# A change to a kernel

A Trainium2 kernel in Tile. Each change is traced through the code before it is run; then its result is given, and at the end why.

## The inputs

From the reference program:

~~~python
D_MODEL = 1024
BATCH = 1
SEQ = 512
DEPTH = 2
GRID_W = 64
CTX_LEN = 256
HEAD_DIM = 64
NA_HEADS = 6
NA_WIN_R = 8
NA_WIN_C = 16
SG_GROUPS = 4
SG_CHUNK = 128
GQA_Q_HEADS = 6
GQA_KV_HEADS = 2
Q_BLOCK = 128
ROPE_THETA = 10000.0
D_A = NA_HEADS * HEAD_DIM
D_B = SG_GROUPS * HEAD_DIM
D_C = GQA_Q_HEADS * HEAD_DIM
D_MIX = D_A + D_B + D_C
D_KV_C = GQA_KV_HEADS * HEAD_DIM
IN_SIZES = (D_A, D_A, D_A, 2 * D_B, D_C, D_KV_C, D_KV_C)
D_IN = 3 * D_A + 2 * D_B + D_C + 2 * D_KV_C
D_FF = int(math.ceil(8 * D_MODEL / 3 / 256)) * 256
N_MOD = 6
ALPHA = (2 * DEPTH) ** 0.25
BETA = (8 * DEPTH) ** -0.25
LN_EPS = 1e-6
kernel_name = "hybrid_na_sgmlp_gqa_deepnorm_prefix"
_drawn_inputs = setup_inputs
def setup_inputs(seed: int = 0) -> dict:
    key = jax.random.key(seed)
    ks = jax.random.split(key, 24)
    n = jax.random.normal
    f = jnp.float32
    return {
        "x": n(ks[0], (BATCH, SEQ, D_MODEL), f),
        "c": n(ks[1], (BATCH, D_MODEL), f),
        "ctx": n(ks[2], (BATCH, CTX_LEN, D_MODEL), f),
        "c_ctx": n(ks[3], (D_MODEL,), f),
        "w_mod": n(ks[4], (DEPTH, D_MODEL, N_MOD * D_MODEL), f) * (0.5 * D_MODEL ** -0.5),
        "b_mod": n(ks[5], (DEPTH, N_MOD * D_MODEL), f) * 0.02,
        "w_in": n(ks[6], (DEPTH, D_MODEL, D_IN), f) * D_MODEL ** -0.5,
        "rpb": n(ks[7], (DEPTH, NA_HEADS, 2 * NA_WIN_R - 1, 2 * NA_WIN_C - 1), f) * 0.02,
        "w_s": n(ks[8], (DEPTH, SG_GROUPS, SG_CHUNK, SG_CHUNK), f) * SG_CHUNK ** -0.5,
        "b_s": n(ks[9], (DEPTH, SG_GROUPS, SG_CHUNK), f) * 0.02,
        "g_sgu": 1.0 + 0.02 * n(ks[10], (DEPTH, D_B), f),
        "g_q": 1.0 + 0.02 * n(ks[11], (DEPTH, HEAD_DIM), f),
        "g_k": 1.0 + 0.02 * n(ks[12], (DEPTH, HEAD_DIM), f),
        "g_out": 1.0 + 0.02 * n(ks[13], (DEPTH, D_MIX), f),
        "w_o": n(ks[14], (DEPTH, D_MIX, D_MODEL), f) * (D_MIX ** -0.5 * BETA),
        "ln1_g": 1.0 + 0.02 * n(ks[15], (DEPTH, D_MODEL), f),
        "ln1_b": 0.02 * n(ks[16], (DEPTH, D_MODEL), f),
        "w_ffn_in": n(ks[17], (DEPTH, D_MODEL, 2 * D_FF), f) * D_MODEL ** -0.5,
        "w_ffn_out": n(ks[18], (DEPTH, D_FF, D_MODEL), f) * (D_FF ** -0.5 * BETA),
        "ln2_g": 1.0 + 0.02 * n(ks[19], (DEPTH, D_MODEL), f),
        "ln2_b": 0.02 * n(ks[20], (DEPTH, D_MODEL), f),
    }
def setup_inputs(seed=0):
    import zlib
    import numpy as np
    out = dict(_drawn_inputs(seed))
    spreads = {}
    factors = {'b_mod': 3.26, 'rpb': 8.0, 'b_s': 8.0, 'g_sgu': 8.0, 'g_q': 8.0, 'g_k': 8.0, 'g_out': 8.0}
    for name, (base, spread) in spreads.items():
        noise = np.random.default_rng([zlib.crc32(name.encode()), seed]).standard_normal(out[name].shape)
        drawn = base * np.exp(spread * noise) if base else spread * noise
        out[name] = jnp.asarray(drawn.astype(out[name].dtype))
    for name, factor in factors.items():
        out[name] = (out[name] * factor).astype(out[name].dtype)
    return out
~~~

## The kernel

This version passes the check below. Parts that the changes do not touch are left out, as marked.

~~~python
import heapq
from contextlib import ExitStack
import numpy as np
import concourse.bass as bass
import concourse.tile as tile
from concourse import mybir
from concourse._compat import with_exitstack
from concourse.masks import make_identity
F32 = mybir.dt.float32
F32R = mybir.dt.float32r
AF = mybir.ActivationFunctionType
ALU = mybir.AluOpType
AX = mybir.AxisListType
PSUM = bass.MemoryType.PSUM
DRAM = bass.MemoryType.DRAM
P = 128
D = 1024
KC = D // P
SEQ = 512
CTX = 256
TOK = SEQ + CTX
NT = TOK // P
NL = SEQ // P
ROWS = 8
COLS = 64
HD = 64
NH = 6
DFF = 2816
NFF = DFF // P
DEPTH = 2
ALPHA = (2 * DEPTH) ** 0.25
EPS = 1e-6
BIG = 1e30
WIN = 256
SPAN = 48 * ROWS
DCP = 63
QA, KA, VA, ZU, ZV, QC, KCOL, VC = 0, 384, 768, 1152, 1408, 1664, 2048, 2176
def head_perm():
    d = np.arange(HD).reshape(2, 2, 16)
    return d.transpose(1, 0, 2).reshape(-1)
# ... lines 41 to 57 left out
N_IN_PIECES = 9
def rope_tables():
    t = np.arange(SEQ)
    f = np.float32
    inv = (1.0 / (f(10000.0) ** (np.arange(16, dtype=f) / f(16)))).astype(f)
    row = (t // COLS).astype(f)
    col = (t % COLS).astype(f)
    ang = np.stack([row[:, None] * inv, col[:, None] * inv], axis=1).astype(f)
    cos = np.cos(ang.astype(np.float64)).astype(f).reshape(SEQ, 32)
    sin = np.sin(ang.astype(np.float64)).astype(f).reshape(SEQ, 32)
    c2 = np.concatenate([cos, cos], axis=1).reshape(NL, P, HD).transpose(1, 0, 2)
    s2 = np.concatenate([sin, -sin], axis=1).reshape(NL, P, HD).transpose(1, 0, 2)
    return np.ascontiguousarray(c2), np.ascontiguousarray(s2)
def window_masks():
    m = np.zeros((3, P, WIN), np.float32)
    for v, (cq0, ck0) in enumerate(((48, 32), (16, 8), (0, 0))):
        cq = cq0 + np.arange(P) // ROWS
        ck = ck0 + np.arange(WIN) // ROWS
        cs = np.clip(cq - 8, 0, COLS - 16)
        ok = (ck[None, :] >= cs[:, None]) & (ck[None, :] < cs[:, None] + 16)
        m[v] = np.where(ok, 0.0, BIG)
    return np.ascontiguousarray(m.transpose(1, 0, 2))
def lay_out(i):
    a = {k: np.asarray(v) for k, v in i.items()}
    L = DEPTH
# ... lines 83 to 113 left out
def bcast_rows(ap, n):
    return bass.AP(tensor=ap.tensor, offset=ap.offset, ap=[[0, P], [1, n]])
class Sched:
    def __init__(self):
        self.t, self.heap, self.n, self.inside, self.polls = 0.0, [], 0, False, []
    def at(self, when, fn):
        heapq.heappush(self.heap, (when, self.n, fn))
        self.n += 1
    def spawn(self, gen, delay=0.0):
        def step():
            d = next(gen, None)
            if d is not None:
                self.at(self.t + d, step)
        self.at(self.t + delay, step)
    def flush(self):
        if self.inside:
            return
        self.inside = True
        for p in self.polls:
            p()
        while self.heap and self.heap[0][0] <= self.t:
            heapq.heappop(self.heap)[2]()
        self.inside = False
    def tick(self, d):
        self.t += d
        self.flush()
    def wait(self, ready):
        while not ready():
            assert self.heap
            self.t = max(self.t, self.heap[0][0])
            self.flush()
    def drain(self):
        self.wait(lambda: not self.heap)
@with_exitstack
def tile_backbone(ctx: ExitStack, tc: tile.TileContext, io, out):
    nc = tc.nc
    ctx.enter_context(tc.manual_schedule())
    sd = Sched()
    def pool(es, name, bufs=1, side=None, space=None):
        kw = dict(name=name, bufs=bufs)
        if side:
            kw["side"] = side
        if space is not None:
            kw["space"] = space
        if space != DRAM:
            kw["reuse_waits"] = "tile"
        return es.enter_context(tc.tile_pool(**kw))
    base = pool(ctx, "base")
    small = pool(ctx, "small", 6)
    dram = pool(ctx, "dram", 1, space=DRAM)
    rawp = pool(ctx, "rawp", 2)
    wap = pool(ctx, "wap", 1)
    ident = base.tile([P, P], F32, name="ident")
    make_identity(nc, ident)
    identr = base.tile([P, P], F32R, name="identr")
    nc.vector.tensor_copy(out=identr, in_=ident)
    mhalf = base.tile([P, 8], F32, name="mhalf")
    nc.gpsimd.memset(mhalf, -0.5)
    modT = [base.tile([P, 2, 4, KC], F32, name=f"modT{l}") for l in range(DEPTH)]
    gout = base.tile([P, DEPTH, KC], F32, name="gout")
    bs = base.tile([P, DEPTH, 4], F32, name="bs")
    cc = base.tile([P, 2, KC], F32, name="cc")
    cs = base.tile([P, KC, 32], F32, name="cs")
    wsT = base.tile([P, 4, P], F32, name="wsT")
    gsg = base.tile([P, 256], F32, name="gsg")
    SH1, SC1, SH2, SC2 = range(4)
    g_dram = dram.tile([DEPTH, 2, 2, D], F32, name="g_dram")
    e_dram = dram.tile([ROWS, DEPTH * NH, DCP, ROWS], F32, name="e_dram")
    t_dram = dram.tile([P, DEPTH * NH, SPAN], F32, name="t_dram")
    x_dram = dram.tile([SEQ, D], F32, name="x_dram")
    hp = pool(ctx, "hT")
    xh = hp.tile([P, KC, SEQ], F32R, name="xh")
    xl = hp.tile([P, KC, SEQ], F32R, name="xl")
    ch = hp.tile([P, KC, CTX], F32R, name="ch")
    cl_ = hp.tile([P, KC, CTX], F32R, name="cl")
    ps = {}
    def open_ps():
        ps["es"] = ExitStack()
        ps["acc"] = pool(ps["es"], "acc", 4, space=PSUM)
        ps["big"] = pool(ps["es"], "big", 2, space=PSUM)
    def acc(name, dt=F32):
        return ps["acc"].tile([P, 512], dt, tag="acc", name=name)
    def big(name, dt=F32):
        return ps["big"].tile([P, 1024], dt, tag="big", name=name)
    def copy_act(o, i, scale=1.0):
        nc.scalar.activation(out=o, in_=i, func=AF.Copy, scale=scale)
    def sub(e, o, a, b):
        e.tensor_tensor(out=o, in0=a, in1=b, op=ALU.subtract)
    class Stream:
        def __init__(self):
            self.items, self.raws, self.done, self.live = [], {}, {}, {}
            self.lp = self.cp = 0
            self.dma_t = 0.0
            self.wb = None
            self.free = {"a": 1, "b": 0}
            self.fast = False
            self.next_t = 0.0
            self.in_phase = True
            self.between = None
            self.mods = {}
            self.gate = {}
        def open_b(self):
            self.es = ExitStack()
            self.wb = pool(self.es, "wbp", 2)
            self.free["b"] = 2
        def close_b(self):
            assert "b" not in self.live.values()
            self.es.close()
            self.free["b"] = 0
        def load(self, ahead=2):
            while self.lp < len(self.items) and self.lp < self.cp + ahead:
                key, src = self.items[self.lp]
                raw = rawp.tile([P, 2048], F32, tag="raw", name="raw")
                dst = raw
                if key[0] == "out":
                    dst = raw.rearrange("p (i n) -> p i n", i=2)
                nc.sync.dma_start(out=dst, in_=src)
                self.dma_t = max(self.dma_t, sd.t + 2.0) + 2.8
                self.raws[key] = (raw, self.dma_t)
                self.lp += 1
        def poll(self, force=False):
            while self.cp < len(self.items):
                key, _ = self.items[self.cp]
                if key not in self.raws:
                    self.load()
                raw, ready = self.raws[key]
                if not force and (ready > sd.t or self.next_t > sd.t):
                    return
                if key[0] == "mod":
                    if key[1:3] not in self.mods:
                        assert not force, key
                        return
                    self.cp += 1
                    self.mods[key[1:3]](raw)
                    self.done[key] = True
                else:
                    b_ok = self.free["b"] and not (key[0] == "o" and self.in_phase)
                    slot = "a" if self.free["a"] else ("b" if b_ok else None)
                    if slot is None:
                        assert not force, key
                        return
                    self.cp += 1
                    self.split(key, raw, slot)
                del self.raws[key]
                self.load()
                if force:
                    return
        def split(self, key, raw, slot):
            self.free[slot] -= 1
            w = (wap if slot == "a" else self.wb).tile([P, 2, 2048], F32R, tag="w", name="w")
            for i in range(2):
                s = slice(1024 * i, 1024 * (i + 1))
                copy_act(w[:, 0, s], raw[:, s])
                e = nc.vector if self.fast or i == 0 else nc.gpsimd
                sub(e, w[:, 1, s], raw[:, s], w[:, 0, s].bitcast(F32))
                if self.between:
                    self.between(i)
# ... lines 271 to 273 left out
        def get(self, *key):
            while key not in self.done:
                self.poll(force=True)
            w = self.done[key]
            return w[:, 0, :], w[:, 1, :]
        def release(self, *key):
            self.free[self.live.pop(key)] += 1
            del self.done[key]
        def finish_mods(self):
            while self.cp < len(self.items) and self.items[self.cp][0][0] == "mod":
                self.poll(force=True)
    st = Stream()
    IN_ORDER = (2, 3, 1, 0, 6, 7, 8, 5, 4)
    def mod_items(l, grp):
        return [(("mod", l, grp, k), io["w_mod"][l, k * P:(k + 1) * P, grp * 2048:(grp + 1) * 2048]) for k in range(KC)]
# ... lines 289 to 313 left out
    def rstd_of(var, n, scale=1.0):
        y = small.tile([P, 4, 8], F32, tag="nw", name="nw")
# ... lines 316 to 330 left out
    def rstd_pool(var, n, scale=1.0):
        y = small.tile([P, 2, 8], F32, tag="pw", name="pw")
        v, r = y[:, 0, 0:n], y[:, 1, 0:n]
        nc.gpsimd.tensor_scalar(out=v, in0=var, scalar1=scale, scalar2=EPS, op0=ALU.mult, op1=ALU.add)
        nc.gpsimd.tensor_tensor(out=r, in0=v, in1=mhalf[:, 0:n], op=ALU.pow)
        return r
    def stats(src, mv, width=D):
        n = max(1, width // 512)
        w = width // n
        s6 = small.tile([P, 2, 6], F32, tag="st", name="st")
        for i in range(n):
            nc.vector.bn_stats(out=s6[:, i, :], in_=src[:, i * w:(i + 1) * w])
        nc.vector.bn_aggr(out=mv, in_=s6[:, 0:n, :].rearrange("p a b -> p (a b)"))
    def make_mod(l, grp, pl, finish, bank):
        state = {"k": 0}
        def step(raw):
            k = state["k"]
            if k == 0:
                state["ps"] = bank("mod_ps")
                state["bm"] = pl.tile([P, 512], F32, tag="bm", name="bm")
                nc.gpsimd.dma_start(out=state["bm"], in_=io["b_mod"][l, grp])
            mp = state["ps"]
            for j in range(4):
                nc.tensor.matmul(
                    mp[32 * j:32 * j + 32, :], lhsT=cs[:, k, :], rhs=raw[:, j * 512:(j + 1) * 512],
                    start=(k == 0), stop=(k == KC - 1),
                )
            sd.t += 0.92
            state["k"] += 1
            if k == KC - 1:
                rows = pl.tile([P, 512], F32, tag="rows", name="rows")
                nc.vector.tensor_tensor(out=rows, in0=mp, in1=state["bm"], op=ALU.add)
                sd.spawn(tail(rows), 0.8)
        def tail(rows):
            kinds = (((SH1, 0.0), (SC1, 1.0)), (0, (SH2, 0.0)), ((SC2, 1.0), 1))[grp]
            tp = acc("mod_tp")
            for i in range(4):
                nc.tensor.transpose(tp[:, i * P:(i + 1) * P], rows[:, i * P:(i + 1) * P], ident)
            yield 0.5
            tv = tp.rearrange("p (i j q) -> p j i q", i=4, j=4)
            for half, kd in enumerate(kinds):
                for s in range(2):
                    if isinstance(kd, tuple):
                        nc.vector.tensor_scalar(
                            out=modT[l][:, s, kd[0], :].rearrange("p (j i) -> p j i", j=2),
                            in0=tv[:, 2 * half:2 * half + 2, :, s], scalar1=kd[1], scalar2=None, op0=ALU.add,
                        )
                    else:
                        for jj in range(2):
                            r = 32 * (2 * half + jj) + s
                            nc.gpsimd.dma_start(out=g_dram[l, kd, s:s + 1, jj * 512:(jj + 1) * 512], in_=rows[r:r + 1, :])
            finish()
        return step
    def split_h(tmp, hi, lo, e_hi, e_lo):
        if e_hi is nc.scalar:
            copy_act(hi, tmp)
        else:
            e_hi.tensor_copy(out=hi, in_=tmp)
        sub(e_lo, lo, tmp, hi.bitcast(F32))
    def ht_tile(t, k):
        if t < NL:
            return xh[:, k, t * P:(t + 1) * P], xl[:, k, t * P:(t + 1) * P]
        t -= NL
        return ch[:, k, t * P:(t + 1) * P], cl_[:, k, t * P:(t + 1) * P]
    def mm3(o, lhs, rhs, ks, cost):
        n = len(ks)
        for i, k in enumerate(ks):
            lh, ll = lhs(k)
            rh, rl = rhs(k)
            nc.tensor.matmul(o, lhsT=lh, rhs=rh, start=(i == 0), stop=False)
            nc.tensor.matmul(o, lhsT=lh, rhs=rl, start=False, stop=False)
            nc.tensor.matmul(o, lhsT=ll, rhs=rh, start=False, stop=(i == n - 1))
            sd.tick(3 * cost)
    def to_ht(l, t0, ns, sh, sc, pl):
        s = 1 if t0 >= NL else 0
        hh, hl = (ch, cl_) if s else (xh, xl)
        c0 = (t0 - NL if s else t0) * P
        for kk in range(KC // 2):
            tp = acc("tr_ps").rearrange("p (i j q) -> p i j q", i=2, j=2)
            tmp = pl.tile([P, 2, 2 * P], F32, tag="htmp", name="htmp")
# ... lines 411 to 415 left out
            for i in range(2):
                k = 2 * kk + i
                nc.scalar.activation(
                    out=tmp[:, i, :], in_=tp[:, i].rearrange("p a b -> p (a b)"), func=AF.Identity,
                    scale=modT[l][:, s, sc, k:k + 1], bias=modT[l][:, s, sh, k:k + 1],
                )
# ... lines 422 to 424 left out
    def norm_pair(xs, ns, rows, after):
        mv = small.tile([P, 2, 2], F32, tag="mv", name="mv")
# ... lines 427 to 449 left out
    def ln_rows(pl, src, tag, e=None):
        r = pl.tile([P, D], F32, tag=tag, name=tag)
        (e or nc.sync).dma_start(out=r, in_=bcast_rows(src, D))
        return r
# ... lines 454 to 457 left out
    lp = pool(late, "late0", 4)
# ... lines 459 to 461 left out
    nT = lp1.tile([P, KC, TOK], F32, name="nT")
    order0 = (4, 5, 0, 1, 2, 3)
    xs0 = {}
    for t in order0:
        xs0[t] = s1.tile([P, D], F32, tag=f"x{t}", name=f"x{t}")
        src = io["x"][t * P:(t + 1) * P, :] if t < NL else io["ctx"][(t - NL) * P:(t - NL + 1) * P, :]
# ... lines 468 to 471 left out
    def load_mod(k):
        raw = s1.tile([P, 2048], F32, tag=f"wm{k % 3}", name="wm")
        nc.sync.dma_start(out=raw, in_=io["w_mod"][0, k * P:(k + 1) * P, 0:2048])
        wm.append(raw)
# ... lines 476 to 480 left out
    def mod_step(k):
        step(wm[k])
        if k + 3 < KC:
            load_mod(k + 3)
    for j in range(0, NT, 2):
        pair = order0[j:j + 2]
        mv = small.tile([P, 2, 2], F32, tag="mv", name="mv")
# ... lines 488 to 503 left out
    sd.t = 34.0
    st.load()
    sd.t = 37.0
# ... lines 507 to 513 left out
    def modulate(s, c0, hh, hl, ks=range(KC)):
        d0 = 0 if s else c0
        for k in ks:
            tmp = lp.tile([P, 2 * P], F32, tag="htmp", name="htmp")
            src, scale, bias = nT[:, k, c0:c0 + CTX], modT[0][:, s, SC1, k:k + 1], modT[0][:, s, SH1, k:k + 1]
            nc.vector.tensor_scalar(out=tmp, in0=src, scalar1=scale, scalar2=bias, op0=ALU.mult, op1=ALU.add)
            hi, lo = hh[:, k, d0:d0 + CTX], hl[:, k, d0:d0 + CTX]
            nc.scalar.activation(out=hi, in_=src, func=AF.Identity, scale=scale, bias=bias)
            sub(nc.gpsimd if k % 2 else nc.vector, lo, tmp, hi.bitcast(F32))
# ... lines 523 to 526 left out
    def modulate_rest():
        for c0, t0 in ((0, 0), (CTX, 2)):
            modulate(0, c0, xh, xl)
            ready[t0] = ready[t0 + 1] = True
            yield 3.5
    sd.spawn(modulate_rest(), 2.0)
    def bias_windows():
        rp = io["rpb"]
        for rq in range(ROWS):
            src = bass.AP(tensor=rp.tensor, offset=rp.offset + 7 - rq, ap=[[DCP * 15, DEPTH * NH], [15, DCP], [1, ROWS]])
            nc.gpsimd.dma_start(out=e_dram[rq], in_=src)
            yield 1.5
        src = e_dram.rearrange("q h d k -> q h (d k)")
        for cq in range(16):
            s0 = (15 - cq) * ROWS
            nc.gpsimd.dma_start(out=t_dram[cq * ROWS:(cq + 1) * ROWS], in_=src[:, :, s0:s0 + SPAN])
            yield 1.5
    for l in range(DEPTH):
        full = l == 0
        qtiles = [4, 5, 0, 1, 2, 3] if full else [0, 1, 2, 3]
        tiles = [4, 5, 0, 1, 2, 3]
        nq = len(qtiles)
# ... lines 549 to 551 left out
        u = onat.tile([P, NT, 256], F32, name="u")
        qT = onat.tile([P, 3, TOK], F32, name="qT")
        oa = qT.rearrange("p c (t d) -> p c t d", t=NT)
        zv = qT.rearrange("p c t -> p (c t)")[:, 0:NT * 256].rearrange("p (t d) -> p t d", t=NT)
        qk = onat.tile([P, NT, 512], F32, name="qk")
        nc.gpsimd.dma_start(out=wsT, in_=io["w_s"][l])
        nc.gpsimd.dma_start(out=gsg, in_=bcast_rows(io["g_sgu"][l], 256))
        def ws(pi):
            hi, lo = st.get("in", l, pi)
            hi = hi.rearrange("p (k n) -> p k n", k=KC)
            lo = lo.rearrange("p (k n) -> p k n", k=KC)
            return lambda k: (hi[:, k, :], lo[:, k, :])
        def natural(w, t):
            o = acc("nat_ps")[:, 0:256]
            mm3(o, lambda k: ht_tile(t, k), w, range(KC), 0.109)
            return o
        def ev_v(t, o):
            v = zv[:, t, :]
            nc.scalar.activation(out=v, in_=o, func=AF.Gelu_apprx_tanh)
            def rest():
                mv = small.tile([P, 2], F32, tag="mv0", name="mv0")
                stats(v, mv, 256)
                r = rstd_pool(mv[:, 1:2], 1)
                nc.vector.tensor_scalar(out=v, in0=v, scalar1=mv[:, 0:1], scalar2=r, op0=ALU.subtract, op1=ALU.mult)
                nc.gpsimd.tensor_tensor(out=v, in0=v, in1=gsg, op=ALU.mult)
                yield None
            sd.spawn(rest(), 0.5)
        vt_ = qtiles if full else tiles[2:]
        for j in range(0, len(vt_), 2):
            for pi in (2, 3):
                w = ws(pi)
                for t in vt_[j:j + 2]:
# ... lines 584 to 587 left out
                    else:
                        nc.scalar.activation(out=u[:, t, :], in_=o, func=AF.Gelu_apprx_tanh)
        st.release("in", l, 2)
        st.release("in", l, 3)
        st.fast = False
        sd.wait(lambda: len(ready) == NT)
        sd.drain()
        late.close()
# ... lines 596 to 598 left out
        kT = adat.tile([P, 3, TOK], F32, name="kT")
        va = adat.tile([P, 9, 384], F32, name="va")
        vc = adat.tile([P, NT, P], F32, name="vc")
        stp = pool(att, "stp", 2, side="right")
        stk = {}
        def stack_a(hd):
            pr, o = hd // 2, (hd % 2) * HD
            a, b = slice(o, o + HD), slice(HD - o, P - o)
            n = nq * P
            q = stp.tile([P, TOK], F32R, tag="Q", name="Q")
            kh = stp.tile([P, TOK], F32R, tag="Kh", name="Kh")
            kl = stp.tile([P, TOK], F32R, tag="Kl", name="Kl")
            qs, ks = qT[a, pr, 0:n], kT[a, pr, :]
            stk["a", hd] = (q, kh, kl)
            copy_act(kh[a], ks)
            nc.gpsimd.tensor_copy(out=q[a, 0:n], in_=qs)
            sub(nc.vector, kl[a], ks, kh[a].bitcast(F32))
            nc.gpsimd.tensor_copy(out=kh[b], in_=kh[a].bitcast(F32))
            sub(nc.vector, q[b, 0:n], qs, q[a, 0:n].bitcast(F32))
            sub(nc.gpsimd, kl[b], ks, kh[a].bitcast(F32))
        with ExitStack() as es:
            sp = pool(es, "spi", 1, side="right")
            gq = sp.tile([P, 2, HD], F32, name="gq")
            nc.gpsimd.dma_start(out=gq[:, 0, :], in_=bcast_rows(io["g_q"][l], HD))
            nc.gpsimd.dma_start(out=gq[:, 1, :], in_=bcast_rows(io["g_k"][l], HD))
            rc = sp.tile([P, 2, NL, HD], F32, name="rc")
            rsn = sp.tile([P, 2, NL, HD], F32, name="rsn")
# ... lines 626 to 633 left out
            def mixing():
                for g in range(4):
                    o = acc("mix_ps")[:, 0:384].rearrange("p (t d) -> p t d", t=NT)[:, 0:nq, :]
                    nc.tensor.matmul(o, lhsT=wsT[:, g, :], rhs=zv[:, 0:nq, g * HD:(g + 1) * HD], start=True, stop=True)
                    sd.t += 0.65
                    ug = u[:, 0:nq, g * HD:(g + 1) * HD]
                    nc.vector.scalar_tensor_tensor(out=ug, in0=o, scalar=bs[:, l, g:g + 1], in1=ug, op0=ALU.add, op1=ALU.mult)
                    yield 1.0
            def rope(t, c0, n, which):
                q = qk[:, t, c0:c0 + n * HD].rearrange("p (h d) -> p h d", h=n)
                if t >= NL:
                    nc.gpsimd.tensor_tensor(out=q, in0=q, in1=gq[:, which:which + 1, :].to_broadcast([P, n, HD]), op=ALU.mult)
                    return
                m1 = sp.tile([P, 4, HD], F32, tag="m1", name="m1")[:, 0:n, :]
                m2 = sp.tile([P, 4, HD], F32, tag="m2", name="m2")[:, 0:n, :]
                nc.vector.tensor_tensor(out=m1, in0=q, in1=rc[:, which, t:t + 1, :].to_broadcast([P, n, HD]), op=ALU.mult)
                nc.vector.tensor_tensor(out=m2, in0=q, in1=rsn[:, which, t:t + 1, :].to_broadcast([P, n, HD]), op=ALU.mult)
                nc.vector.tensor_tensor(out=q[:, :, 0:32], in0=m1[:, :, 0:32], in1=m2[:, :, 32:64], op=ALU.add)
                nc.vector.tensor_tensor(out=q[:, :, 32:64], in0=m1[:, :, 32:64], in1=m2[:, :, 0:32], op=ALU.add)
            def ev_c(t, o, c0):
                sq = sp.tile([P, 256], F32, tag="sq", name="sq")
                nc.scalar.activation(out=sq, in_=o, func=AF.Square)
                ss = small.tile([P, 8], F32, tag="ss", name="ss")
                nc.vector.tensor_reduce(out=ss[:, 0:4], in_=sq.rearrange("p (h d) -> p h d", h=4), axis=AX.X, op=ALU.add)
                r = rstd_pool(ss[:, 0:4], 4, 1.0 / HD)
                def rest():
                    nc.vector.tensor_tensor(
                        out=qk[:, t, c0:c0 + 256].rearrange("p (h d) -> p h d", h=4), in0=o.rearrange("p (h d) -> p h d", h=4),
                        in1=r.rearrange("p (h o) -> p h o", o=1).to_broadcast([P, 4, HD]), op=ALU.mult,
                    )
                    if c0 == 0:
                        rope(t, 0, 4, 0)
                    else:
                        rope(t, 384, 2, 1)
                        if t in qtiles:
                            rope(t, 256, 2, 0)
# ... lines 670 to 696 left out
            def col_major(dst, px, scale=1.0):
                nc.scalar.activation(
                    out=dst[:, 0:SEQ].rearrange("p (c r) -> p r c", r=ROWS),
                    in_=px.rearrange("p (r c) -> p r c", r=ROWS), func=AF.Copy, scale=scale,
                )
            def ev_qk(dst, pr, scale):
                def f(px, pc):
                    col_major(dst[:, pr, :], px, scale)
                    if pc is not None:
                        nc.vector.tensor_scalar(out=dst[:, pr, SEQ:TOK], in0=pc, scalar1=scale, scalar2=None, op0=ALU.mult)
                return f
            def v_tiles(vt, starts, dst):
                for b in range(len(starts) // 3):
                    tp = acc("vt_ps").rearrange("p (i q) -> p i q", i=4)
                    for i in range(3):
                        s = starts[3 * b + i]
                        nc.tensor.transpose(tp[:, i, :], vt[:, s:s + P], ident)
                    sd.t += 0.33
                    nc.vector.tensor_copy(out=dst[:, 3 * b:3 * b + 3, :], in_=tp[:, 0:3, :])
                    yield 0.5
            def ev_va(pr):
                def f(px, pc):
                    vt = sp.tile([P, TOK], F32, tag="vt", name="vt")
                    col_major(vt, px)
                    nc.vector.tensor_copy(out=vt[:, SEQ:TOK], in_=pc)
                    sd.spawn(v_tiles(vt, [0, 128, 256, 384, 64, 192, 320, 512, 640], va[:, :, pr * P:(pr + 1) * P]), 0.9)
                return f
            def ev_vc(px, pc):
                vt = sp.tile([P, TOK], F32, tag="vt", name="vt")
                copy_act(vt[:, 0:SEQ], px)
                nc.vector.tensor_copy(out=vt[:, SEQ:TOK], in_=pc)
                sd.spawn(v_tiles(vt, [i * P for i in range(NT)], vc), 0.9)
            if full:
                sd.spawn(bias_windows())
            transposed(6, (ev_qk(kT, 0, 1.0), ev_qk(kT, 1, 1.0)), (True, True))
            transposed(7, (ev_qk(kT, 2, 1.0), ev_qk(qT, 2, -0.125)), (True, full))
            transposed(8, (ev_qk(qT, 0, -0.125), ev_qk(qT, 1, -0.125)), (full, full))
            sd.at(sd.t + 1.0, lambda: stack_a(0))
            sd.at(sd.t + 8.0, lambda: stack_a(1))
            transposed(5, (ev_va(0), ev_va(1)), (True, True))
            transposed(4, (ev_va(2), ev_vc), (True, True))
            sd.drain()
        st.close_b()
        ps.pop("es").close()
        wes = ExitStack()
        w1 = pool(wes, "wk1", 1)
        w2 = pool(wes, "wk2", 2)
        w3 = pool(wes, "wk3", 3)
        w4 = pool(wes, "wk4", 4)
# ... lines 746 to 749 left out
        def open_ring(width, n):
            if "es" in ring:
                ring["es"].close()
            ring["es"] = ExitStack()
            rp = pool(ring["es"], "ring", 1, space=PSUM)
            ring["free"] = [rp.tile([P, width], F32, name=f"ring{i}") for i in range(n)]
        def take():
            return ring["free"].pop(0)
        def give(r):
            ring["free"].append(r)
# ... lines 760 to 764 left out
        for grp in ((1, 2), (1,))[l]:
            mods_a.append(grp)
            st.mods[l, grp] = make_mod(l, grp, tp1, mods_a.pop, lambda name: macc.tile([P, 512], F32, tag="mod", name=name))
        tbz = tp1.tile([P, 7, WIN], F32, name="tbz")
        nc.gpsimd.memset(tbz[:, 6, :], 0.0)
        def merge_scale(src, width, ts_, pl):
            n = len(ts_)
            ss = small.tile([P, 8], F32, tag="ss", name="ss")
            for i, t in enumerate(ts_):
                sq = pl.tile([P, 384], F32, tag="sq", name="sq")
                so = sq[:, 0:width].rearrange("p (c d) -> p c d", d=P)
                nc.scalar.activation(out=so, in_=src[:, :, t, :], func=AF.Square, accum_out=ss[:, i:i + 1])
            r = rstd_pool(ss[:, 0:n], n, 1.0 / width)
            for i, t in enumerate(ts_):
                o = src[:, :, t, :]
                nc.gpsimd.tensor_scalar(out=o, in0=o, scalar1=r[:, i:i + 1], scalar2=None, op0=ALU.mult)
        def merge_chunk(src, c, k, perm, t0, n):
            hh, hl = (ch, cl_) if t0 >= NL else (xh, xl)
            d0 = (t0 - NL if t0 >= NL else t0) * P
            tp = acc("mg_ps")
            for i in range(n):
                nc.tensor.transpose(tp[:, i * P:(i + 1) * P], src[:, c, t0 + i, :], ident)
            sd.t += n * 0.11
            tmp = w2.tile([P, 512], F32, tag="mtmp", name="mtmp")
            if perm and t0 == 0:
                o_ap = tmp.rearrange("p (r c) -> p c r", r=ROWS)
                i_ap = tp.rearrange("p (c r) -> p c r", r=ROWS)
            else:
                o_ap, i_ap = tmp[:, 0:n * P], tp[:, 0:n * P]
            copy_act(o_ap, i_ap, gout[:, l, k:k + 1])
            split_h(tmp[:, 0:n * P], hh[:, k, d0:d0 + n * P], hl[:, k, d0:d0 + n * P], nc.vector, nc.gpsimd)
        def merge_tile(src, ncn, k0, t, pl, tag):
            hh, hl = (ch, cl_) if t >= NL else (xh, xl)
            d0 = (t - NL if t >= NL else t) * P
            tp = acc("mt_ps").rearrange("p (c q) -> p c q", c=4)
            tmp = pl.tile([P, 4, P], F32, tag=tag, name="mtmp")
            for c in range(ncn):
                nc.tensor.transpose(tp[:, c, :], src[:, c, t, :], ident)
            sd.t += 0.33
            for c in range(ncn):
                copy_act(tmp[:, c, :], tp[:, c, :], gout[:, l, k0 + c:k0 + c + 1])
            split_h(tmp[:, 0:ncn, :], hh[:, k0:k0 + ncn, d0:d0 + P], hl[:, k0:k0 + ncn, d0:d0 + P], nc.vector, nc.gpsimd)
        runs = ((0, NL), (NL, 2)) if full else ((0, NL),)
        ob = u.rearrange("p t (c d) -> p c t d", d=P)
        oc = qk[:, :, 0:384].rearrange("p t (c d) -> p c t d", d=P)
        def table_a(hd):
            traw = tp1.tile([P, SPAN], F32, tag="traw", name="traw")
            nc.sync.dma_start(out=traw, in_=t_dram[:, l * NH + hd, :])
            tb = tbz[:, 3 * (hd % 2):3 * (hd % 2) + 3, :]
            nc.sync.dma_start(out=tb, in_=io["mask"])
            stk["traw", hd] = traw
        def table_b(hd):
            traw = stk["traw", hd]
            tb = tbz[:, 3 * (hd % 2):3 * (hd % 2) + 3, :]
            win = bass.AP(tensor=traw.tensor, offset=traw.offset, ap=[list(traw.ap[0]), [64, 3], [1, WIN]])
            sub(nc.gpsimd, tb, tb, win)
        def split_c(key, c0, ts_):
            n = len(ts_)
            w = w2.tile([P, NT, P], F32R, tag="qn", name="qn")
            src = qk[:, 0:n, c0:c0 + HD]
            nc.gpsimd.tensor_copy(out=w[:, 0:n, 0:HD], in_=src)
            sub(nc.gpsimd, w[:, 0:n, HD:P], src, w[:, 0:n, 0:HD].bitcast(F32))
            stk[("s",) + key] = w
        def half(w, n, d):
            h = n // 2
            r = acc("half_ps")
            for i in range(h):
                nc.tensor.transpose(r.bitcast(F32R)[:, i * P:(i + 1) * P], w[:, d * h + i, :], identr)
            sd.t += 0.056 * h
            return slice(d * h * P, (d + 1) * h * P), r[:, 0:h * P]
        def stack_k(kv, d):
            if d == 0:
                stk["k", kv] = tuple(stp.tile([P, TOK], F32R, tag=f"K{c}", name=f"K{c}") for c in "hl")
            kh, kl = stk["k", kv]
            s, r = half(stk["s", "k", kv], NT, d)
            for e, o0 in ((copy_act, 0), (nc.vector.tensor_copy, HD)):
                e(kh[o0:o0 + HD, s], r[0:HD])
                e(kl[o0:o0 + HD, s], r[HD:P])
        def stack_c(hd, d):
            if d == 0:
                stk["c", hd] = (stp if hd in (0, 1, 3, 4) else stk["pc"]).tile([P, TOK], F32R, tag="Q", name="Q")
            s, r = half(stk["s", "q", hd], nq, d)
            (copy_act if d else nc.vector.tensor_copy)(stk["c", hd][:, s], r)
        class Unit:
            def col(self, j):
                return j * P if self.nch <= 4 else (j // 3) * 512 + (j % 3) * P
        units = []
        order = [("a", hd, t) for hd in range(NH) for t in qtiles]
        order += [("c", hd, t) for hd in range(3) for t in qtiles] + [("c", hd, t) for t in qtiles for hd in range(3, 6)]
        for kind, hd, t in order:
            un = Unit()
            un.kind, un.hd, un.t, un.i = kind, hd, t, len(units)
            units.append(un)
        def emit_scores(un):
            t, hd = un.t, un.hd
            mn = small.tile([P, 1], F32, tag="mn", name="mn")
            pt = w4.tile([P, TOK], F32, tag="p", name="p")
            if un.i % 2 == 0:
                un.sm = small.tile([P, 2], F32, tag="sm", name="sm")
# ... lines 864 to 886 left out
            S = take()
# ... lines 888 to 907 left out
        def emit_exp(un):
            nc.scalar.activation(out=un.pt[:, 0:un.nk], in_=un.src, func=AF.Exp, scale=-1.0, bias=un.mn, accum_out=un.ss)
        def emit_trans(un):
            pT = w3.tile([P, NT, P], F32, tag="pT", name="pT")
            for j in range(un.nch):
                c = un.col(j)
                nc.tensor.transpose(un.S[:, c:c + P], un.pt[:, j * P:(j + 1) * P], ident)
            un.pT = pT
        def emit_copy(un):
            pT = un.pT.rearrange("p a b -> p (a b)")
            if un.nch <= 4:
                copy_act(pT[:, 0:un.nch * P], un.S[:, 0:un.nch * P])
            else:
                h = un.nch // 2 * P
                copy_act(pT[:, 0:h], un.S[:, 0:h])
                nc.vector.tensor_copy(out=pT[:, h:2 * h], in_=un.S[:, 512:512 + h])
            give(un.S)
        def emit_pv(m):
            pair = units[2 * m:2 * m + 2]
            o = pvp.tile([P, 512], F32, tag="pv", name="o_ps")
            n = pair[0].nch
            for i in range(n):
                for d, un in enumerate(pair):
                    nc.tensor.matmul(o[d * HD:(d + 1) * HD, 0:P], lhsT=un.vs[i], rhs=un.pT[:, i, :], start=(i == 0), stop=(i == n - 1))
            pair[0].o = o
        def evac_pv(m):
            un = units[2 * m]
            un.oT = w2.tile([P, P], F32, tag="oT", name="oT")
            nc.vector.tensor_copy(out=un.oT, in_=un.o[:, 0:P])
            un.rs = small.tile([P, 2], F32, tag="rsm", name="rsm")
            nc.vector.reciprocal(out=un.rs, in_=un.sm)
        def emit_back(m):
            un = units[2 * m]
            nc.tensor.transpose(un.o[:, P:2 * P], un.oT, ident)
        def emit_norm(m):
            u0, u1 = units[2 * m:2 * m + 2]
            for d, un in enumerate((u0, u1)):
                nc.vector.tensor_scalar(out=un.dst, in0=u0.o[:, P + d * HD:P + (d + 1) * HD], scalar1=u0.rs[:, d:d + 1], scalar2=None, op0=ALU.mult)
        nu = len(units)
        jobs = {}
        def at(i, f, *args):
            jobs.setdefault(i, []).append((f, args))
        def close_tabs():
            tes.close()
            stk["pces"] = ExitStack()
            stk["pc"] = pool(stk["pces"], "pcq", 2)
        first_c = NH * nq
        at(-1, table_a, 0)
        at(-1, table_b, 0)
        at(-1, table_a, 1)
        at(0, table_b, 1)
        for hd in range(2, NH):
            b0 = hd * nq
            if hd % 2 == 0:
                at(b0 - 5, stack_a, hd)
            else:
                at(b0 - nq - 2, stack_a, hd)
            at(b0 - nq - 2, table_a, hd)
            at(b0 - 4, table_b, hd)
        for j, (c, (t0, n)) in enumerate([(c, r) for c in range(2) for r in runs]):
            at(5 + 2 * j, merge_chunk, ob, c, 3 + c, False, t0, n)
        at(2, merge_scale, ob, 256, list(range(nq)), w1)
        f = first_c
        kcol = lambda kv: 384 + kv * HD
        at(f - nq - 5, split_c, ("k", 0), kcol(0), tiles)
        at(f - nq - 4, split_c, ("q", 0), 0, qtiles)
        at(f - 4, split_c, ("q", 1), HD, qtiles)
        at(f - 2, close_tabs)
        at(f - 2, split_c, ("k", 1), kcol(1), tiles)
        for d in range(2):
            at(f - nq - 3 + d, stack_k, 0, d)
            at(f - nq - 1 + d, stack_c, 0, d)
            at(f + d, stack_c, 1, d)
            at(f + 2 + d, stack_k, 1, d)
        for hd, b0, b1 in ((2, nq - 4, nq - 1), (3, nq + 1, nq + 3), (4, 2 * nq - 4, 2 * nq - 1), (5, 2 * nq - 2, 2 * nq + 1)):
            at(f + b0, split_c, ("q", hd), hd * HD, qtiles)
            for d in range(2):
                at(f + b1 + d, stack_c, hd, d)
        for j, (t0, n) in enumerate(runs):
            at(f + 2 + j, merge_scale, oa, 384, list(range(t0, t0 + n)), w1)
        for j, (c, (t0, n)) in enumerate([(c, r) for c in range(3) for r in runs]):
            at(f + 7 + j, merge_chunk, oa, c, c, True, t0, n)
        c3 = f + 3 * nq
        last = []
        for j, t in enumerate(qtiles):
            e = c3 + 3 * j + 5
            if e + 2 < nu + 2:
                at(e, merge_scale, oc, 384, [t], w1)
                at(e + 2, merge_tile, oc, 3, 5, t, w2, "mtmp")
            else:
                last.append(t)
        def run_jobs(i):
            for f_, args in jobs.pop(i, []):
                f_(*args)
        run_jobs(-1)
        nxt, td = [0], [0]
        def trans_upto(n):
            news = units[td[0]:n]
            for un in news:
                emit_trans(un)
            td[0] = max(td[0], n)
            return news
        def scores_upto(i):
            news = []
            while nxt[0] < nu and nxt[0] <= i + (2 if units[nxt[0]].kind == "c" else 3):
                if nxt[0] == first_c:
                    for un in trans_upto(first_c):
                        emit_copy(un)
                    open_ring(1024, 3)
                emit_scores(units[nxt[0]])
                news.append(units[nxt[0]])
                nxt[0] += 1
            return news
        def rest(news):
            for un in news:
                emit_min(un)
                emit_exp(un)
        rest(scores_upto(-1))
        for i in range(nu + 2):
            pv = i // 2 - 1 if i % 2 == 0 else -1
            back = (i - 3) // 2 if i % 2 else -1
            fresh = trans_upto(min(i + 1, nu))
            if i + 2 == first_c:
                st.finish_mods()
# ... lines 1032 to 1046 left out
            if back >= 0:
                emit_norm(back)
            run_jobs(i)
            sd.tick(2.1 if units[min(i, nu - 1)].kind == "c" else 1.5)
        assert not jobs, sorted(jobs)
        stk["pces"].close()
        ring["es"].close()
        pes.close()
# ... lines 1055 to 1057 left out
        st.open_b()
        st.in_phase = False
        xes = ExitStack()
        xp = pool(xes, "xp")
        x = xp.tile([P, NT, D], F32, name="x")
        late = ExitStack()
        lp = pool(late, "late", 2)
        lp3 = pool(late, "late3", 3)
        lp1 = pool(late, "late1", 1)
        streams = (0, 1) if full else (0,)
        G = [ln_rows(lp1, g_dram[l, 0, s], f"g{s}", nc.gpsimd) for s in streams]
        for t in qtiles:
            if full:
                src = io["x"][t * P:(t + 1) * P, :] if t < NL else io["ctx"][(t - NL) * P:(t - NL + 1) * P, :]
            else:
                src = x_dram[t * P:(t + 1) * P, :]
            nc.gpsimd.dma_start(out=x[:, t, :], in_=src)
        rows = [ln_rows(lp1, io["lnp"][l, i], f"l{i}", nc.gpsimd) for i in range(2)]
        mdone = set(qtiles) - set(last)
        def tail_merge():
            for t in last:
                merge_scale(oc, 384, [t], lp)
                yield 3.0
                merge_tile(oc, 3, 5, t, lp, "htmp")
                yield 2.0
                mdone.add(t)
        st.fast = True
        sd.spawn(tail_merge())
        def residual(t, o, c0, n):
            tmp = lp.tile([P, 512], F32, tag="htmp", name="wtmp")[:, 0:n]
            xs_ = x[:, t, c0:c0 + n]
            nc.vector.tensor_tensor(out=tmp, in0=o, in1=G[1 if t >= NL else 0][:, c0:c0 + n], op=ALU.mult)
            nc.vector.scalar_tensor_tensor(out=xs_, in0=xs_, scalar=ALPHA, in1=tmp, op0=ALU.mult, op1=ALU.add)
        def ow(pi):
            hi, lo = st.get("o", l, pi)
            hi = hi.rearrange("p (k n) -> p k n", k=KC)
            lo = lo.rearrange("p (k n) -> p k n", k=KC)
            return lambda k: (hi[:, k, :], lo[:, k, :])
        for pi in range(2):
            w = ow(pi)
            for t in qtiles:
                sd.wait(lambda: t in mdone)
                o = acc("wo_ps")[:, 0:256]
# ... lines 1101 to 1103 left out
        w2_, w3_ = ow(2), ow(3)
        st.fast = False
        ready2 = {}
        def chain(t0, rows, l_, sh, sc, flags, aff=True):
            ns = [lp3.tile([P, D], F32, tag="n", name="n") for _ in range(2)]
            def after():
                yield from to_ht(l_, t0, ns, sh, sc, lp)
                flags[t0] = flags[t0 + 1] = True
            return norm_pair([x[:, t0 + i, :] for i in range(2)], ns, rows, after)
        for j, t in enumerate(qtiles):
            o = acc("wo_ps")
            mm3(o[:, 0:256], lambda k: ht_tile(t, k), w2_, range(KC), 0.109)
# ... lines 1116 to 1123 left out
        def ffn_in(g):
# ... lines 1125 to 1136 left out
            for pi, (hh, hl, c0, n, g0, tt) in enumerate(parts):
                if g == 0:
                    sd.wait(lambda: tt in ready2)
                for i, (hi, lo) in enumerate(wv_):
# ... lines 1141 to 1145 left out
                    if gg is None:
# ... lines 1147 to 1151 left out
                        gg = (gp.tile([P, 2, TOK], F32R, tag="gh", name="gh"), gp.tile([P, 2, TOK], F32R, tag="gl", name="gl"))
                    if pi == len(parts) - 1:
                        st.release("fin", l, 2 * g + i)
                    sg = lp.tile([P, 512], F32, tag="htmp", name="sg")[:, 0:n]
# ... lines 1156 to 1159 left out
        def ffn_out(gs, gts, fin=None):
# ... lines 1161 to 1165 left out
            for t in (range(nq) if fin else qtiles):
# ... lines 1167 to 1174 left out
                tmp = lp3.tile([P, D], F32, tag="n", name="ytmp")
# ... lines 1176 to 1185 left out
                def store():
                    for i in range(2):
                        tt = t - 1 + i
                        nc.sync.dma_start(out=out[tt * P:(tt + 1) * P, :], in_=x[:, tt, :])
                    yield None
# ... lines 1191 to 1193 left out
            def spill():
                for i in range(2):
                    tt = t - 1 + i
                    nc.gpsimd.dma_start(out=x_dram[tt * P:(tt + 1) * P, :], in_=x[:, tt, :])
                yield None
# ... lines 1199 to 1201 left out
        NG = NFF // 2
        prev = None
        mods_left = []
        for g in range(NG):
            cur = ffn_in(g)
            if g == 0:
                sd.wait(lambda: len(ready2) == nq)
                for t in qtiles:
                    copy_act(x[:, t, :], x[:, t, :], ALPHA)
                G = [ln_rows(lp1, g_dram[l, 1, s], f"g{s}", nc.gpsimd) for s in streams]
# ... lines 1212 to 1231 left out
_INS = ["x", "ctx", "cc", "w_mod", "b_mod", "w_in", "w_o", "w_ffn_in", "w_ffn_out", "rpb", "w_s", "b_s", "g_sgu", "g_q", "g_k",
        "g_out", "lnp", "cos", "sin", "mask"]
def build(nc, arrays):
    io = {k: nc.dram_tensor(f"in_{k}_dram", arrays[k].shape, F32, kind="ExternalInput").ap() for k in _INS}
    out = nc.dram_tensor("out_dram", (SEQ, D), F32, kind="ExternalOutput").ap()
    with tile.TileContext(nc) as tc:
        tile_backbone(tc, io, out)
def kernel(**inputs):
    import concourse.bacc as bacc
    from concourse.bass_utils import run_bass_kernel_spmd
    arrays = lay_out(inputs)
    nc = bacc.Bacc("TRN2", target_bir_lowering=False, num_devices=1)
    build(nc, arrays)
    r = run_bass_kernel_spmd(nc, [{f"in_{k}_dram": arrays[k] for k in _INS}], core_ids=[0])
    return r.results[0]["out_dram"].reshape(1, SEQ, D)
~~~

## The check

Each version is built for the chip and then run in the instruction-level simulator with its race detector on. The run must end, and the outputs must be finite and agree with the reference within bounds. A version can fail by a data race, a semaphore race, a deadlock, NaN or inf, wrong values, a read of memory that it has not written, or a refusal by the build. The simulator fills memory that was never written with NaN and refuses most reads of bytes that still belong to an earlier tile. Tile gives a tile its slot at its first write; tiles of one tag take their slots in the order in which the code first writes them, while other ready work may be reordered; a deadlock over slots is found when the kernel is built.

## Change 1, to the kernel above

~~~diff
--- before.py
+++ after.py
@@ -228,7 +228,7 @@
                 if key[0] == "out":
                     dst = raw.rearrange("p (i n) -> p i n", i=2)
                 nc.sync.dma_start(out=dst, in_=src)
-                self.dma_t = max(self.dma_t, sd.t + 2.0) + 2.8
+                self.dma_t = max(self.dma_t, sd.t + 2.2) + 2.95
                 self.raws[key] = (raw, self.dma_t)
                 self.lp += 1
         def poll(self, force=False):
@@ -611,9 +611,9 @@
             qs, ks = qT[a, pr, 0:n], kT[a, pr, :]
             stk["a", hd] = (q, kh, kl)
             copy_act(kh[a], ks)
-            nc.gpsimd.tensor_copy(out=q[a, 0:n], in_=qs)
-            sub(nc.vector, kl[a], ks, kh[a].bitcast(F32))
-            nc.gpsimd.tensor_copy(out=kh[b], in_=kh[a].bitcast(F32))
+            nc.vector.tensor_copy(out=q[a, 0:n], in_=qs)
+            sub(nc.gpsimd, kl[a], ks, kh[a].bitcast(F32))
+            nc.vector.tensor_copy(out=kh[b], in_=ks)
             sub(nc.vector, q[b, 0:n], qs, q[a, 0:n].bitcast(F32))
             sub(nc.gpsimd, kl[b], ks, kh[a].bitcast(F32))
         with ExitStack() as es:
@@ -767,17 +767,15 @@
             st.mods[l, grp] = make_mod(l, grp, tp1, mods_a.pop, lambda name: macc.tile([P, 512], F32, tag="mod", name=name))
         tbz = tp1.tile([P, 7, WIN], F32, name="tbz")
         nc.gpsimd.memset(tbz[:, 6, :], 0.0)
-        def merge_scale(src, width, ts_, pl):
-            n = len(ts_)
-            ss = small.tile([P, 8], F32, tag="ss", name="ss")
-            for i, t in enumerate(ts_):
-                sq = pl.tile([P, 384], F32, tag="sq", name="sq")
-                so = sq[:, 0:width].rearrange("p (c d) -> p c d", d=P)
-                nc.scalar.activation(out=so, in_=src[:, :, t, :], func=AF.Square, accum_out=ss[:, i:i + 1])
-            r = rstd_pool(ss[:, 0:n], n, 1.0 / width)
-            for i, t in enumerate(ts_):
-                o = src[:, :, t, :]
-                nc.gpsimd.tensor_scalar(out=o, in0=o, scalar1=r[:, i:i + 1], scalar2=None, op0=ALU.mult)
+        def merge_sq(src, width, t, pl):
+            ss = small.tile([P, 1], F32, tag="ss", name="ss")
+            sq = pl.tile([P, 384], F32, tag="sq", name="sq")
+            so = sq[:, 0:width].rearrange("p (c d) -> p c d", d=P)
+            nc.scalar.activation(out=so, in_=src[:, :, t, :], func=AF.Square, accum_out=ss)
+            stk["r", width, t] = rstd_pool(ss, 1, 1.0 / width)
+        def merge_scale(src, width, t):
+            o = src[:, :, t, :]
+            nc.vector.tensor_scalar(out=o, in0=o, scalar1=stk["r", width, t], scalar2=None, op0=ALU.mult)
         def merge_chunk(src, c, k, perm, t0, n):
             hh, hl = (ch, cl_) if t0 >= NL else (xh, xl)
             d0 = (t0 - NL if t0 >= NL else t0) * P
@@ -822,7 +820,7 @@
             n = len(ts_)
             w = w2.tile([P, NT, P], F32R, tag="qn", name="qn")
             src = qk[:, 0:n, c0:c0 + HD]
-            nc.gpsimd.tensor_copy(out=w[:, 0:n, 0:HD], in_=src)
+            nc.vector.tensor_copy(out=w[:, 0:n, 0:HD], in_=src)
             sub(nc.gpsimd, w[:, 0:n, HD:P], src, w[:, 0:n, 0:HD].bitcast(F32))
             stk[("s",) + key] = w
         def half(w, n, d):
@@ -965,8 +963,10 @@
             at(b0 - nq - 2, table_a, hd)
             at(b0 - 4, table_b, hd)
         for j, (c, (t0, n)) in enumerate([(c, r) for c in range(2) for r in runs]):
-            at(5 + 2 * j, merge_chunk, ob, c, 3 + c, False, t0, n)
-        at(2, merge_scale, ob, 256, list(range(nq)), w1)
+            at(nq + 4 + 2 * j, merge_chunk, ob, c, 3 + c, False, t0, n)
+        for j in range(nq):
+            at(j, merge_sq, ob, 256, j, w1)
+            at(j + 3, merge_scale, ob, 256, j)
         f = first_c
         kcol = lambda kv: 384 + kv * HD
         at(f - nq - 5, split_c, ("k", 0), kcol(0), tiles)
@@ -983,17 +983,19 @@
             at(f + b0, split_c, ("q", hd), hd * HD, qtiles)
             for d in range(2):
                 at(f + b1 + d, stack_c, hd, d)
-        for j, (t0, n) in enumerate(runs):
-            at(f + 2 + j, merge_scale, oa, 384, list(range(t0, t0 + n)), w1)
+        for j, t in enumerate(qtiles):
+            at(f - nq + j + 4, merge_sq, oa, 384, t, w1)
+            at(f - nq + j + 7, merge_scale, oa, 384, t)
         for j, (c, (t0, n)) in enumerate([(c, r) for c in range(3) for r in runs]):
-            at(f + 7 + j, merge_chunk, oa, c, c, True, t0, n)
+            at(f + 8 + j, merge_chunk, oa, c, c, True, t0, n)
         c3 = f + 3 * nq
         last = []
         for j, t in enumerate(qtiles):
             e = c3 + 3 * j + 5
-            if e + 2 < nu + 2:
-                at(e, merge_scale, oc, 384, [t], w1)
-                at(e + 2, merge_tile, oc, 3, 5, t, w2, "mtmp")
+            if e + 3 < nu + 2:
+                at(e, merge_sq, oc, 384, t, w1)
+                at(e + 2, merge_scale, oc, 384, t)
+                at(e + 3, merge_tile, oc, 3, 5, t, w2, "mtmp")
             else:
                 last.append(t)
         def run_jobs(i):
@@ -1047,7 +1049,7 @@
             if back >= 0:
                 emit_norm(back)
             run_jobs(i)
-            sd.tick(2.1 if units[min(i, nu - 1)].kind == "c" else 1.5)
+            sd.tick(2.3 if units[min(i, nu - 1)].kind == "c" else 1.6)
         assert not jobs, sorted(jobs)
         stk["pces"].close()
         ring["es"].close()
@@ -1076,8 +1078,10 @@
         mdone = set(qtiles) - set(last)
         def tail_merge():
             for t in last:
-                merge_scale(oc, 384, [t], lp)
-                yield 3.0
+                merge_sq(oc, 384, t, lp)
+                yield 1.5
+                merge_scale(oc, 384, t)
+                yield 0.5
                 merge_tile(oc, 3, 5, t, lp, "htmp")
                 yield 2.0
                 mdone.add(t)
~~~

### Trace

**Step 1. The hunks.**
1. `Stream.load`: the modelled arrival `dma_t` uses 2.2 and 2.95. No buffer; it moves the emission times of `poll`.
2. `stack_a`: `q[a]` and `kh[b]` move to `nc.vector`, `kl[a]` to `nc.gpsimd`; `kh[b]` is now made from `ks`. Tags `Q`, `Kh`, `Kl`.
3. `merge_scale` splits into `merge_sq` (tags `ss`, `sq`, `pw`; result in `stk["r", width, t]`) and a `merge_scale` on vector.
4. `split_c`: the high copy moves to vector, tag `qn`.
5. `ob` jobs: squares at j, scales at j+3, chunks from nq+4.
6. `oa` jobs: squares at f-nq+j+4, scales at +7, chunks from f+8; `oc` jobs at e, e+2, e+3 with the condition `e + 3 < nu + 2`.
7. Ticks of 2.3 and 1.6.
8. `tail_merge` uses the two new functions.

**Step 2. Modelled times.** They only decide when `poll` emits a split or a mod step. Could a later poll meet an `assert not force`? A split needs `free`, which `release` raises in program order; a later split sees at least as many releases. Could `finish_mods` force the last step of group 1 and all of group 2 without a flush between, so that a second `rows` tile is written before the first `tail` reads it? Layer 0 has 16 mod items at about 3 to 3.5 us each, so roughly 50 to 56. The loop before i = 34 gives 34 × 1.6 = 54.4, plus 16 × 0.92 = 14.7 from the steps, about 69. At most a few group 2 steps could remain, and group 1's tail has long been flushed. Layer 1 has one group: 8 items against 22 × 1.6 = 35. `close_tabs` runs in the same i as `finish_mods`; whatever waits for the last tail is in the lines left out around 1032 to 1046, which the change does not touch.

**Step 3. `stack_a`.** For hd 0, a = 0:64 and b = 64:128. ACT writes `kh[0:64]` from `ks`; vector writes `q[0:64]`; GpSimd writes `kl[0:64] = ks - kh[0:64]`; vector writes `kh[64:128]` from `ks`; vector writes `q[64:128] = qs - q[0:64]`; GpSimd writes `kl[64:128]`. Each cross-engine read follows its writer in program order on tracked tiles, so a semaphore is generated. The vector read of `q[a]` after the vector write of `q[a]` is a same-engine dependence; the Trainium skill's VectorE page says that DRAIN alone does not make it safe, but the tracker records it as a read-after-write on the same tile, and another copy stands between them.

Do two vector SBUF inputs start in different quadrants? `qs` and `q[a]` both start at o, so no. GpSimd reads `ks` and `kh[a]`, also both at o, and its two outputs are disjoint.

Is `kh[b]` the right value? Before, it was the ACT-rounded high part; now vector rounds `ks` into F32R itself. Should the two roundings differ in a last bit, the difference is multiplied only by `q[b]`, the low part of q, which is negligible. `stack_k` already fills its two halves with ACT and vector copies of one source. A vector copy into F32R is also a legal producer, as for `identr`.

**Step 4. `merge_sq` and `merge_scale` operands.** `ss` is [P, 1] F32, and `accum_out=ss` takes one value per partition. `rstd_pool(ss, 1, ...)` writes `y[:, 0, 0:1]` and `y[:, 1, 0:1]` on GpSimd, all in SBUF. The vector `tensor_scalar` reads `src[:, :, t, :]` and a [P, 1] F32 pointer scalar, both from partition 0. Its output has exactly the input's access pattern, so no shifted overlap arises. Tag `ss` also carries [P, 8] tiles; slots take the larger size.

**Step 5. Slots of `pw` held across jobs.** `small` has 6 bufs. `ob`, nq = 6: i = 0, 1, 2 run squares 0, 1, 2; at i = 3, `merge_scale` 0 was appended first (j = 0), then square 3. Middle: i = 4 runs scale 1, then square 4. Last: square 5 at i = 5, scale 5 at i = 8. Three live at most, so a seventh allocation finds the first one read. `oa` keeps the same distance of three, `oc` has one live at a time, and `tail_merge` one. No printed job between them calls `rstd_pool`. Scratch `sq` in `w1` ends with the ACTIVATE.

**Step 6. Order for `ob`.** `u` is complete after `mixing` and `sd.drain()`. Scales end at i = nq+2; chunks begin at nq+4 (10, 12, 14, 16 for layer 0; 8, 10 for layer 1). Every chunk reads scaled data.

**Step 7. Is `oa` normalised before it is squared?** `emit_norm(back)` with `back = (i - 3) // 2` handles units 2m, 2m+1 at i = 2m+3, ahead of `run_jobs(i)`. Head 5's unit for `qtiles[j]` is f-nq+j, with f-nq even (30 and 20). For j = 0: unit 30 at i = 33, square at 34. For j = 1: unit 31 at 33, square at 35. For j = 5: unit 35 at 37, square at 39. Layer 1, j = 3: unit 23 at 25, square at 27. Each norm comes first. The expression for `un.dst` is among the lines left out of `emit_scores`; it is unchanged.

Does an in-place write to `qT` spoil a later reader? The last `stack_a` that reads `qT` is hd 4 at b0 - 5 = f-2nq-5, or hd 5 at f-nq-2; scales start at f-nq+7. The last scale is at f+6 in both layers, the first chunk at f+8.

Correction on hd 4 and hd 5: with b0 = 4nq and 5nq, the jobs are at 4nq-5 and 4nq-2, which is f-2nq-5 and f-2nq-2. Both are earlier still.

**Step 8. `oc` and the tail.** For tile j the last unit is c3+3j+2, normalised by c3+3j+5 = e, before the jobs of e. Scale at e+2 and `merge_tile` at e+3 keep the order. The condition gives 3j+8 < 3nq+2, so j < nq-2; the last two tiles (2 and 3) now enter `last`, where formerly only tile 3 did. The last kept job is at c3+3(nq-3)+8 = nu-1, within the loop to nu+1, so `assert not jobs` holds. Key `("r", 384, t)` is shared by `oa` and `oc`; the `oa` readers end at f+6 and `oc` writes begin at f+3nq+5, so no stale value is read.

`split_c` for q head 5 reads `qk` at f+2nq-2, ahead of any `oc` scale.

The tail writes `stk["r", 384, t]` before its own read, and `sd.wait(lambda: t in mdone)` guards both tiles in the first `pi` pass. `oc` must stay open until then: the pass over tile 3 needed the same tile object, and that wait comes after tile 2's. The exact close is in lines left out.

**Step 9. `split_c`.** Vector writes `w[:, 0:n, 0:HD]` and GpSimd subtracts it afterwards, a tracked cross-engine dependence on one tile, all partitions from 0. `half` transposes after both.

**Step 10. Weighing.** No fault was found. The riskiest new access is the delayed read of `stk["r", width, t]` in `merge_scale`, closed by `small = pool(ctx, "small", 6)` against three live slots; next is the early square of `oa`, closed by `emit_norm(back)` before `run_jobs(i)`. What remains is emission shifts through unseen lines. The forecast is that the version passes.

Verdict before the run: it passes the check (chance of passing: 88 in 100).

### Result

The version deadlocked.

~~~text
DeadlockException: Deadlock detected!
Tile mg_ps_2444 (needed by I-2445, InstMatmult from kernel.py::784) is waiting for a slot of tag 'acc' of pool 'aux' (bufs=1); all of that tag's slots are held by mod_tp_2414.
Tile raw_2458 (needed by I-2459, InstDMACopy from kernel.py::230) is waiting for a slot of tag 'raw' (without tag= or offset=, a tile's tag is its name) of pool 'rawp' (bufs=2); all of that tag's slots are held by raw_2340, raw_2394.
If the tiles on a line above must be live at the same time, raise bufs= for their tag or give some of them another tag.
  line 1248, in kernel: build(nc, arrays)
  line 1241, in build: with tile.TileContext(nc) as tc:
~~~

## Trying a fix

The first line says that `mg_ps`, written by `merge_chunk`, needs the only `acc` slot of pool `aux`, still held by `mod_tp`. In `make_mod`, `tail` writes `mod_tp`, then reaches `yield 0.5` before it emits the reads. `Sched` puts the second half at `self.t + 0.5`, so it misses the current flush. A chunk in the next `run_jobs` is emitted before the next tick, and its transposes wait for reads that come behind them. The `raw` line likely follows: the queued mod steps are stuck behind that transpose. The trigger is likely layer 0's chunks moving from 5, 7, 9, 11 to 10, 12, 14, 16, where group 1's tail ends. A repair should leave no yield while `mod_tp` is live. Moving the yield ahead covers every job and time; shifting jobs again would only rely on modelled times.

~~~diff
--- before.py
+++ after.py
@@ -364,8 +364,8 @@
         def tail(rows):
             kinds = (((SH1, 0.0), (SC1, 1.0)), (0, (SH2, 0.0)), ((SC2, 1.0), 1))[grp]
+            yield 0.5
             tp = acc("mod_tp")
             for i in range(4):
                 nc.tensor.transpose(tp[:, i * P:(i + 1) * P], rows[:, i * P:(i + 1) * P], ident)
-            yield 0.5
             tv = tp.rearrange("p (i j q) -> p j i q", i=4, j=4)
             for half, kd in enumerate(kinds):
~~~

`mod_tp` is now written and read within one step of `tail`, and `merge_chunk`, `merge_tile` and `half` with its callers also write and read their `acc` tile without a yield. No order of jobs can therefore leave the single slot open. `rows`, the reads and `finish()` keep their emission times; only four transposes come later. The remaining risk is a second fault from the shifted jobs or ticks, in lines left out, that the deadlock hid. Chance of passing: 87 in 100.

The patched version deadlocked.

~~~text
DeadlockException: Deadlock detected!
Tile raw_12422 (needed by I-12423, InstDMACopy from kernel.py::230) is waiting for a slot of tag 'raw' (without tag= or offset=, a tile's tag is its name) of pool 'rawp' (bufs=2); all of that tag's slots are held by raw_11175, raw_11237.
Tile qn_11816 (needed by I-11817, InstTensorCopy from kernel.py::823) is waiting for a slot of tag 'qn' (without tag= or offset=, a tile's tag is its name) of pool 'wk2' (bufs=2); all of that tag's slots are held by qn_11753, qn_11777.
Tile half_ps_11846 (needed by I-11847, InstMatmult from kernel.py::830) is waiting for a slot of tag 'acc' of pool 'aux' (bufs=1); all of that tag's slots are held by half_ps_11841.
If the tiles on a line above must be live at the same time, raise bufs= for their tag or give some of them another tag.
  line 1248, in kernel: build(nc, arrays)
[cut]
~~~

### A second try, on top of the first

The first fault is gone: no `mod_tp` is named, and another deadlock that it hid now shows. In layer 1 (nq = 4, f = 24) q head 4 is split at f+4, head 3 at f+5, head 5 at f+6, while both `qn` slots stay in use until `stack_c` at f+8. The change put `split_c`'s first write on vector, so `qn_11816` stalls that queue. At f+7 two `stack_c` calls follow: the vector copy of `half_ps_11841` is behind the stall, `half_ps_11846` waits for it, and the freeing transposes come later. `raw_12422` likely follows from the stall. On GpSimd the wait held up none of this. Head 2's split at f is also third, after q head 1 and k 1. The repair must keep two `qn` tiles live: head 2 splits at f+2, head 5 at f+8. This keeps the vector copy and adds no SBUF.

~~~diff
--- before.py
+++ after.py
@@ -980,5 +980,5 @@
             at(f + d, stack_c, 1, d)
             at(f + 2 + d, stack_k, 1, d)
-        for hd, b0, b1 in ((2, nq - 4, nq - 1), (3, nq + 1, nq + 3), (4, 2 * nq - 4, 2 * nq - 1), (5, 2 * nq - 2, 2 * nq + 1)):
+        for hd, b0, b1 in ((2, 2, nq - 1), (3, nq + 1, nq + 3), (4, 2 * nq - 4, 2 * nq - 1), (5, max(8, 2 * nq - 2), 2 * nq + 1)):
             at(f + b0, split_c, ("q", hd), hd * HD, qtiles)
             for d in range(2):
~~~

Layer 0 keeps its indices, 2 and 10. In layer 1 head 2 is split at f+2, after q head 1 ends at f+1 and before its stack at f+3; head 5 is split at f+8, after both second halves, which are registered earlier, and before f+9. No `qn` write then waits for a later job. A further hidden stall on vector, or a fault in lines left out or in the values, remains possible but less likely. Chance of passing: 85 in 100.

The patched version passed the check.

The run confirms that both deadlocks are gone in the simulated check; the version was not run on a chip. The patch cures both faults and keeps the change's vector copies. It gives up the gap between the `mod_tp` transposes and their reads, and in layer 1 leaves heads 2 and 5 one unit between split and first stack. The first try said that no order of jobs could leave the `acc` slot open. The second message shows the limit of that: `half_ps` holds the slot without any yield, because its vector copy is behind a stalled write. Neither split move was tested alone, and head 2's third tile was never reported. That the moved chunks met group 1's `tail` rests on modelled times and left-out lines.

## Why change 1 failed

Two rules decide it. The first comes from the first message: with one slot for a tag, the next tile waits until the holder's last access (here a read), and under `manual_schedule()` that access must not stand in its engine's queue behind work that depends on the waiting write. Here `merge_chunk` puts the vector copy of `split_h`, which depends on the `mg_ps` transposes through `copy_act`, ahead of the vector reads of `mod_tp`. Before the change, likely only the job and clock timing kept other `acc` users out of the gap in `tail`.

The second comes from the second message: under `manual_schedule()`, a first write that waits for a slot holds back everything behind it on its engine. In layer 1 three `qn` tiles overlapped before the change too, at f and at f+6. Their first write was on GpSimd, and the wait there did not hold back the vector copies of `half_ps` that free `acc`, so the transposes that release `qn` could run. On vector the wait at f+6 closed a cycle. The patched schedule has at most two live tiles at each split, the new one included.

On a chip. The build stops while the instructions are being ordered, so no program exists and nothing reaches a chip.

The trace in hindsight. Step 2 went wrong. It said that the modelled times "only decide when `poll` emits a split or a mod step". They also decide when `tail` resumes after `yield 0.5`. The step asked about a second `rows` tile and about `assert not force`, but never which tile `tail` holds across its yield. Step 6 then checked the new chunk positions 10, 12, 14, 16 and 8, 10 only for scaled data, not for PSUM slots.

The printed code shows the danger. `mod_tp` and `mg_ps` both come from `acc`, and `run_jobs(i)` lies between two ticks. The code that binds `acc` to `aux` is left out, but both messages name that pool with `bufs=1`. This fits the bank count: `open_ring(1024, 3)` takes 3 × 4 KiB, six of the eight banks, and `pvp` at least one, so one bank at most remains for such a pool during the c units.

Step 9 missed the second fault. It checked the data dependence in `split_c`, but did not count the live `qn` tiles against `w2`'s two slots in layer 1, nor ask what lies behind a stalled first write on its new engine.

Step 10 also ranked the risks wrongly: it put the `pw` slots and the early `oa` squares first and left the emission shifts as what remains. The orders counted in steps 5, 7 and 8 hold.

To carry over. When a change moves jobs or modelled times under manual scheduling, list every generator that yields between writing a pool tile and its last read, and check that no job which can run in that gap takes the same tag with all its slots held. When it moves a tile's first write to another engine, count the live tiles of that tag at each such write, in every layer, and check that nothing behind a waiting write is needed to free the slot.
